# A change to a kernel

A Trainium2 kernel in raw Bass. Each change is traced through the code before it is run; then its result is given, and at the end why.

## The inputs

From the reference program:

~~~python
D_MODEL = 1024
BATCH = 1
SEQ = 1024
DEPTH = 2
RET_HEADS = 4
RET_DK = 128
RET_DV = 256
RET_CHUNK = 128
RET_THETA = 10000.0
DIL_HEADS = 8
DIL_HD = 64
DIL_PAIRS = ((128, 1), (512, 4), (2048, 16))
DIL_BLOCK = 128
ROPE_THETA = 500000.0
ROPE_DIMS = DIL_HD // 4
GDN_HEADS = 8
GDN_DK = 128
GDN_DV = 128
GDN_CHUNK = 64
GDN_CONV = 4
D_FF = 2816
FFN_CONV = 3
DN_ALPHA = (2.0 * DEPTH) ** 0.25
DN_BETA = (8.0 * DEPTH) ** -0.25
EPS = 1e-5
N_EVEN = (DEPTH + 1) // 2
N_ODD = DEPTH // 2
RET_QK_W = RET_HEADS * RET_DK
RET_V_W = RET_HEADS * RET_DV
DIL_W = DIL_HEADS * DIL_HD
EV_IN = 2 * RET_QK_W + 2 * RET_V_W + 3 * DIL_W
EV_MIX = RET_V_W + DIL_W
GDN_W = GDN_HEADS * GDN_DK
OD_IN = 4 * GDN_W + 2 * GDN_HEADS
kernel_name = "hybrid_retention_dilated_gdn_deepnorm"
F32 = jnp.float32
_drawn_inputs = setup_inputs
def setup_inputs(seed: int = 0) -> dict:
    key = jax.random.key(seed)
    ks = jax.random.split(key, 20)
    nrm = lambda kk, shape, scale: jax.random.normal(kk, shape, F32) * scale
    x = nrm(ks[0], (BATCH, SEQ, D_MODEL), 1.0)
    start = jax.random.randint(ks[1], (BATCH, 1), 0, 4096, dtype=jnp.int32)
    positions = start + jnp.arange(SEQ, dtype=jnp.int32)[None, :]
    ev_w_in = nrm(ks[2], (N_EVEN, D_MODEL, EV_IN), D_MODEL ** -0.5)
    ev_w_out = nrm(ks[3], (N_EVEN, EV_MIX, D_MODEL), EV_MIX ** -0.5 * DN_BETA)
    od_w_in = nrm(ks[4], (N_ODD, D_MODEL, OD_IN), D_MODEL ** -0.5)
    od_conv_w = nrm(ks[5], (N_ODD, GDN_CONV, 3 * GDN_W), GDN_CONV ** -0.5)
    od_a_log = jnp.log(jax.random.uniform(ks[6], (N_ODD, GDN_HEADS), F32, 1.0, 16.0))
    dt = jnp.exp(jax.random.uniform(ks[7], (N_ODD, GDN_HEADS), F32, math.log(1e-3), math.log(1e-1)))
    od_dt_bias = dt + jnp.log(-jnp.expm1(-dt))
    od_norm_w = 1.0 + nrm(ks[8], (N_ODD, GDN_DV), 0.02)
    od_w_out = nrm(ks[9], (N_ODD, GDN_W, D_MODEL), GDN_W ** -0.5 * DN_BETA)
    ffn_w_up = nrm(ks[10], (DEPTH, D_MODEL, 2 * D_FF), D_MODEL ** -0.5)
    ffn_conv_w = nrm(ks[11], (DEPTH, FFN_CONV, 2 * D_FF), FFN_CONV ** -0.5)
    ffn_conv_b = nrm(ks[12], (DEPTH, 2 * D_FF), 0.01)
    ffn_w_down = nrm(ks[13], (DEPTH, D_FF, D_MODEL), D_FF ** -0.5 * DN_BETA)
    ln1_g = 1.0 + nrm(ks[14], (DEPTH, D_MODEL), 0.02)
    ln1_b = nrm(ks[15], (DEPTH, D_MODEL), 0.01)
    ln2_g = 1.0 + nrm(ks[16], (DEPTH, D_MODEL), 0.02)
    ln2_b = nrm(ks[17], (DEPTH, D_MODEL), 0.01)
    return {"x": x, "positions": positions, "ev_w_in": ev_w_in, "ev_w_out": ev_w_out,
            "od_w_in": od_w_in, "od_conv_w": od_conv_w, "od_a_log": od_a_log,
            "od_dt_bias": od_dt_bias, "od_norm_w": od_norm_w, "od_w_out": od_w_out,
            "ffn_w_up": ffn_w_up, "ffn_conv_w": ffn_conv_w, "ffn_conv_b": ffn_conv_b,
            "ffn_w_down": ffn_w_down, "ln1_g": ln1_g, "ln1_b": ln1_b,
            "ln2_g": ln2_g, "ln2_b": ln2_b}
def setup_inputs(seed=0):
    import zlib
    import numpy as np
    out = dict(_drawn_inputs(seed))
    spreads = {}
    factors = {'od_norm_w': 24.525, 'ffn_conv_b': 8.0, 'ln1_b': 3.571, 'ln2_b': 3.768}
    for name, (base, spread) in spreads.items():
        noise = np.random.default_rng([zlib.crc32(name.encode()), seed]).standard_normal(out[name].shape)
        drawn = base * np.exp(spread * noise) if base else spread * noise
        out[name] = __import__('jax').numpy.asarray(drawn.astype(out[name].dtype))
    for name, factor in factors.items():
        out[name] = (out[name] * factor).astype(out[name].dtype)
    return out
~~~

## The kernel

This version passes the check below. Parts that the changes do not touch are left out, as marked.

~~~python
from contextlib import ExitStack
import numpy as np
import concourse.bass as bass
import concourse.mybir as mybir
from concourse.alu_op_type import AluOpType as ALU
P = 128
SEQ = 1024
D = 1024
TT = SEQ // P
KD = D // P
NB = 512
HALF_T = TT // 2
# ... lines 13 to 18 left out
EV_MIX = RET_HEADS * RET_DV + DIL_HEADS * DIL_HD
# ... lines 20 to 23 left out
KF = D_FF // P
# ... lines 25 to 34 left out
class Scope:
# ... lines 36 to 38 left out
    def sbuf(self, name, shape, dt=F32, side=None):
        return self.ctx.enter_context(self.nc.sbuf_tensor(f"{self.prefix}_{name}", shape, dt, side=side))
    def psum(self, name, shape, dt=F32):
        return self.ctx.enter_context(self.nc.psum_tensor(f"{self.prefix}_{name}", shape, dt))
    def sem(self, name):
        self.sems.append(self.nc.alloc_semaphore(name=f"{self.prefix}_{name}"))
        return self.sems[-1]
# ... lines 46 to 49 left out
def f32(ap):
    return ap.bitcast(F32)
# ... lines 52 to 57 left out
class Ahead:
    def __init__(self, sc, name, place, cuts, sources, n_in):
        self.place, self.sources = place, sources
# ... lines 61 to 69 left out
    def split_hi(self, act):
        hi, lo, raw = self.place
        for sem in self.w_in[:len(self.sources)]:
            act.wait_ge(sem, 16)
        for cut in self.cuts:
            act.copy(hi[:, cut], raw[:, cut]).then_inc(self.hi_ready, 1)
    def split_lo(self, dve):
        hi, lo, raw = self.place
        for i, cut in enumerate(self.cuts):
            dve.wait_ge(self.hi_ready, i + 1)
            dve.tensor_tensor(lo[:, cut], raw[:, cut], f32(hi[:, cut]), ALU.subtract).then_inc(self.lo_ready, 1)
def project_tokens(nc, name, xhi, xlo, w, n_tiles, out, x_dram=None, beside=None, func=ACT.Copy,
                   stored=None, first=None, places=None):
    with ExitStack() as ctx:
        sc = Scope(nc, ctx, name)
        w_raw = sc.sbuf("w_raw", [P, KD, NB])
# ... lines 86 to 94 left out
        hi_ready = first.hi_ready if first else sc.sem("hi_ready")
        lo_ready = first.lo_ready if first else sc.sem("lo_ready")
# ... lines 97 to 101 left out
        KH = KD // 2
        if x_dram is not None:
            x_raw = sc.sbuf("x_raw", [P, KD, SEQ])
# ... lines 105 to 112 left out
        block = ctx.enter_context(nc.Block())
        @block.sync
        def _(sp):
            def load_w(n, s):
                sp.wait_ge(lo_ready, KD * n + KH * (s + 1))
# ... lines 118 to 120 left out
            def load_x(h, k):
                sp.dma_start(x_raw[:, k, half(h)], x_dram[:, k, half(h)]).then_inc(x_in[h][k], 16)
# ... lines 123 to 137 left out
        def _(act):
# ... lines 139 to 141 left out
            def split_x(h, k):
                act.wait_ge(x_in[h][k], 16)
                act.copy(xhi[:, k, half(h)], x_raw[:, k, half(h)]).then_inc(x_hi_ready, 1)
            def split_hi(n, with_x=False, done=0):
                for k in range(done, KD):
                    if k % KH == 0:
                        act.wait_ge(w_in[k // KH], 16 * n + 16)
                    act.wait_ge(w_used, KD * n + k + 1)
                    act.copy(at(w_hi, k), w_raw[:, k]).then_inc(hi_ready, 1)
                    if with_x:
                        split_x(0, k)
# ... lines 153 to 180 left out
        def _(dve):
            def split_x(h, k):
                dve.wait_ge(x_hi_ready, h * KD + k + 1)
                dve.tensor_tensor(xlo[:, k, half(h)], x_raw[:, k, half(h)], f32(xhi[:, k, half(h)]),
                                  ALU.subtract).then_inc(x_lo_ready, 1)
            def split_lo(n, with_x=False, done=0):
                for k in range(done, KD):
                    dve.wait_ge(hi_ready, KD * n + k + 1)
                    dve.tensor_tensor(at(w_lo, k), w_raw[:, k], f32(at(w_hi, k)), ALU.subtract).then_inc(lo_ready, 1)
                    if with_x:
                        split_x(0, k)
# ... lines 192 to 204 left out
            def _(pool):
                other.run("pool", pool)
        @block.tensor
        def _(pe):
# ... lines 209 to 229 left out
                            other.run("pe_early", pe)
                        if first_tile and h == 0 and k == 2 and other:
                            other.run("pe_between", pe)
            pe.sem_inc(w_used, KD)
# ... lines 234 to 253 stand in the diff
        bank = acc[:].rearrange("p s g (f t) -> p (s g f) t", f=2)
        taps_in = sc.sem("taps_in")
        first_in, first_hi, first_lo = first.w_in[0], first.hi_ready, first.lo_ready
        raw_in = [sc.sem(f"raw_in{s}") for s in range(2)]
# ... lines 258 to 264 stand in the diff
        hi_done, lo_done = sc.sem("hi_done"), sc.sem("lo_done")
        prod_done = sc.sem("prod_done")
        u1_done, u2_done, u3_done, u4_done = (sc.sem(f"u{n}_done") for n in range(1, 5))
        c11_done, c12_done, c21_done, c22_done = (sc.sem(f"c{e}_done") for e in (11, 12, 21, 22))
        tap_done = sc.sem("tap_done")
        tap_added = sc.sem("tap_added")
# ... lines 271 to 276 stand in the diff
        whole_hi, whole_lo = ([place[part].rearrange("p (g k n) -> p g k n", g=2, k=KD) for place in places] for part in range(2))
        def slot(part, i):
            place, at = (places[0], i) if i < 3 else (places[1], i - 3)
            return place[part][:, at * KH * P:(at + 1) * KH * P].rearrange("p (k n) -> p k n", k=KH)
        def source(m, i):
            raw = w_raw[:, m % 2]
            return (raw[:, 0, chunks[0]], sums[:, 1], sums[:, 0], sums[:, 2], raw[:, 0, chunks[1]], sums[:, 3],
                    raw[:, 1, chunks[1]])[i]
        def operand(i):
            def quarter(k, t):
                return [x[:, chunks[k], toks[t]] for x in (xhi, xlo)]
            def difference(n):
                return [x[:, n] for x in (t_hi, t_lo)]
# ... lines 290 to 299 stand in the diff
        @block.sync
        def _(sp):
            def load_raw(j):
                sp.dma_start(w_raw[:, j % 2], w[j]).then_inc(raw_in[j % 2], 16)
            def store_h(j):
                sp.wait_ge(h_done, j + 1)
                sp.dma_start(h_dram[j], h[:, j % 2]).then_inc(h_stored[j % 2], 16)
            load_raw(1)
            sp.dma_start(taps[:], taps_dram).then_inc(taps_in, 16)
            load_raw(2)
            sp.wait_ge(first_lo, 2)
            load_raw(3)
            for m in range(W):
                store_h(m)
                if m + 2 < W:
                    sp.wait_ge(lo_done, ORDER * (m + 1))
                    load_raw(m + 4)
            sp.wait_ge(prod_done, ORDER * (W - 1) + 3)
            following.load(sp)
            store_h(KF - 2)
            store_h(KF - 1)
        @block.tensor
        def _(pe):
            def whole(j, cuts):
                pe.wait_ge(first_lo, j + 1)
                done = {(g, f): 0 for g in range(2) for f in range(2)}
                for n, (g, f, ks) in enumerate(cuts):
# ... lines 327 to 332 left out
                    if n == 1 and j == 1:
                        mm.then_inc(early_done, 1)
                    if n in (len(cuts) - 3, len(cuts) - 1):
                        mm.then_inc(whole_done, 1)
            def product(m, i):
                pe.wait_ge(lo_done, ORDER * m + i + 1)
# ... lines 339 to 357 left out
                if i == 1 and m == 0:
                    pe.wait_ge(t_lo_done, 3 * KH)
                if i == 2 and m == 0:
                    pe.wait_ge(t_lo_done, 4 * KH)
                hi, lo = operand(i)
# ... lines 363 to 367 left out
            whole(1, [(g, 1, range(KH)) for g in range(2)]
                  + [(0, 0, range(KD)), (0, 1, range(KH, KD)), (1, 0, range(KD)), (1, 1, range(KH, KD))])
            for m in range(W):
                for i in range(ORDER):
                    product(m, i)
        @block.scalar
        def _(act):
# ... lines 375 to 392 stand in the diff
                if i in (1, 2, 3, 5):
                    act.wait_ge(sums_done, 4 * m + {2: 1, 1: 2, 3: 3, 5: 4}[i])
                if m > 0:
                    act.wait_ge(prod_done, ORDER * (m - 1) + i + 1)
                else:
                    act.wait_ge(whole_done, 2 if i < 3 else 4)
                act.copy(slot(0, i), source(m, i)).then_inc(hi_done, 1)
            def keep_first(m):
                act.wait_ge(prod_done, ORDER * m + 1)
                if m > 0:
                    act.wait_ge(c11_done, m)
                act.copy(u1[:], result(m, 0)).then_inc(u1_done, 1)
            def last_tap(j, g):
                if j < PLAIN:
                    act.wait_ge(evicted, 2 * j + g + 1)
                elif g == 0:
                    act.wait_ge(c11_done, j - PLAIN + 1)
                    act.wait_ge(c12_done, j - PLAIN + 1)
                else:
                    act.wait_ge(c22_done, j - PLAIN + 1)
                    act.wait_ge(c21_done, j - PLAIN + 1)
                if j > 0:
                    act.wait_ge(h_done, j)
                act.activation(conv[:, g], c[:, g], ACT.Identity, bias=tap(j, g, FFN_CONV),
                               scale=tap(j, g, FFN_CONV - 1)).then_inc(tap_done, 1)
# ... lines 418 to 437 stand in the diff
            for i in range(3, ORDER):
                split_hi(0, i)
            for m in range(W):
                more = m + 1 < W
                keep_first(m)
                if more:
                    split_hi(m + 1, 0)
                silu(m + PLAIN - 1)
# ... lines 446 to 448 left out
                if more:
                    split_hi(m + 1, 4)
                    split_hi(m + 1, 5)
                else:
                    following.split_hi(act)
                last_tap(m + PLAIN, 0)
                if more:
                    split_hi(m + 1, 6)
                last_tap(m + PLAIN, 1)
            silu(LAST)
# ... lines 459 to 483 stand in the diff
                dve.wait_ge(raw_in[m % 2], 16 * (m // 2) + (16 if m % 2 == 0 else 32))
                if m > 0:
                    dve.wait_ge(lo_done, ORDER * (m - 1) + 6)
                else:
                    dve.wait_ge(t_lo_done, 4 * KH)
                dve.tensor_tensor(sums[:, 0], a21, a22, ALU.add).then_inc(sums_done, 1)
                dve.wait_ge(sums_done, 4 * m + 1)
                dve.tensor_tensor(sums[:, 1], sums[:, 0], a11, ALU.subtract).then_inc(sums_done, 1)
                dve.tensor_tensor(sums[:, 2], a11, a21, ALU.subtract).then_inc(sums_done, 1)
                dve.wait_ge(sums_done, 4 * m + 2)
                dve.tensor_tensor(sums[:, 3], a12, sums[:, 1], ALU.subtract).then_inc(sums_done, 1)
            def split_lo(m, i):
                dve.wait_ge(hi_done, ORDER * m + i + 1)
                if i == 5:
                    dve.wait_ge(sums_done, 4 * m + 4)
                dve.tensor_tensor(slot(1, i), source(m, i), f32(slot(0, i)), ALU.subtract).then_inc(lo_done, 1)
            def add_u2(m):
                dve.wait_ge(prod_done, ORDER * m + 2)
# ... lines 502 to 506 left out
            def add_u4(m):
                dve.wait_ge(prod_done, ORDER * m + 3)
# ... lines 509 to 513 left out
            def add_c22(m):
                dve.wait_ge(prod_done, ORDER * m + 4)
                dve.wait_ge(u4_done, m + 1)
                dve.wait_ge(up_done, m + PLAIN)
                dve.tensor_tensor(c[:, 1, toks[1]], result(m, 3), u4[:], ALU.add).then_inc(c22_done, 1)
# ... lines 519 to 522 left out
            def add_c11(m):
                dve.wait_ge(prod_done, ORDER * m + 5)
                dve.wait_ge(gate_done, 2 * (m + PLAIN) - 1)
                dve.tensor_tensor(c[:, 0, toks[0]], result(m, 4), u1[:], ALU.add).then_inc(c11_done, 1)
            def add_c12(m):
                dve.wait_ge(prod_done, ORDER * m + 6)
                dve.tensor_tensor(c[:, 0, toks[1]], result(m, 5), u4[:], ALU.add).then_inc(c12_done, 1)
            def add_c21(m):
                dve.wait_ge(prod_done, ORDER * m + 7)
                dve.wait_ge(u3_done, m + 1)
                dve.tensor_tensor(c[:, 1, toks[0]], result(m, 6), u3[:], ALU.add).then_inc(c21_done, 1)
            def other_taps(j, g):
                dve.wait_ge(tap_done, 2 * j + g + 1)
                dve.scalar_tensor_tensor(out=conv[:, g, 1:SEQ], in0=c[:, g, 0:SEQ - 1], scalar=tap(j, g, 1),
                                         in1=conv[:, g, 1:SEQ], op0=ALU.mult, op1=ALU.add).then_inc(tap_added, 1)
                dve.wait_ge(tap_added, 2 * j + g + 1)
                last = dve.scalar_tensor_tensor(out=conv[:, g, 2:SEQ], in0=c[:, g, 0:SEQ - 2], scalar=tap(j, g, 0),
                                                in1=conv[:, g, 2:SEQ], op0=ALU.mult, op1=ALU.add)
                last.then_inc(gate_done if g == 0 else up_done, 1)
# ... lines 542 to 566 stand in the diff
                j = m + PLAIN
                if more:
                    add_sources(m + 1)
                other_taps(j - 1, 0)
                add_u2(m)
                if more:
                    split_lo(m + 1, 0)
# ... lines 574 to 587 left out
                if more:
                    split_lo(m + 1, 4)
                    split_lo(m + 1, 5)
                add_c21(m)
                if more:
                    split_lo(m + 1, 6)
# ... lines 594 to 618 stand in the diff
        w_hi, w_lo = (part.rearrange("p (s n) -> p s n", s=2) for part in place[:2])
        if a_dram is not None:
            a_raw = sc.sbuf("a_raw", [P, 2, HALF])
            a_in = [sc.sem(f"a_in{s}") for s in range(2)]
        a_hi = sc.sbuf("a_hi", [P, 2, HALF], F32R)
# ... lines 624 to 633 left out
        w_in = first.w_in if first else [sc.sem(f"w_in{s}") for s in range(2)]
# ... lines 635 to 637 left out
        hi_ready = first.hi_ready if first else sc.sem("hi_ready")
        lo_ready = first.lo_ready if first else sc.sem("lo_ready")
# ... lines 640 to 647 left out
        shifted = sc.sem("shifted")
        nmr_done = sc.sem("nmr_done")
        normed = sc.sem("normed")
        scaled = sc.sem("scaled")
# ... lines 652 to 657 stand in the diff
        def sums(t):
            return acc[:, t % HALF_T].rearrange("p b n -> p (b n)")
        def a_part(k, s, hf):
            if a_dram is not None:
                return a_raw[:, s]
            return a[:, ds(k, 1), hf * HALF:(hf + 1) * HALF].rearrange("p a t -> p (a t)")
        def beside(t):
            return t > HALF_T and t % 2 == 1
        def wait_finished(eng, t):
            if beside(t):
                eng.wait_ge(finished[1], (t - HALF_T) // 2 + 1)
            else:
                eng.wait_ge(finished[0], t + 1 if t <= HALF_T else HALF_T + (t - HALF_T) // 2 + 1)
        def turned_ps(t):
            return sums(t).rearrange("p (k t) -> p k t", t=P)
        block = ctx.enter_context(nc.Block())
        @block.sync
        def _(sp):
# ... lines 676 to 678 left out
            def load(step, k, s, hf):
                sp.wait_ge(lo_ready, 2 * step + 2)
                sp.dma_start(w_raw[:, s], w[ds(k, 1)].rearrange("a p n -> (a p) n")).then_inc(w_in[s], 16)
# ... lines 682 to 685 left out
            if a_dram is not None:
                for s in range(2):
                    sp.wait_ge(a_stored[s], 16)
# ... lines 689 to 694 left out
            if a_dram is not None:
                for s in range(2):
                    sp.wait_ge(a_stored[s], 16 * KP)
# ... lines 698 to 714 left out
        def _(act):
            if first:
                for s in range(2):
# ... lines 718 to 720 left out
                    act.copy(a_hi[:, s], a_part(s, s, 0)).then_inc(hi_ready, 1)
            for hf in range(2):
                with act.Fori(1 if first and hf == 0 else 0, KP) as i:
                    for s in range(2):
                        step = hf * k_tiles + 2 * i + s
                        act.wait_ge(step_done, step + 1)
                        if a_dram is not None:
                            act.wait_ge(a_in[s], 16 * (hf * KP + i) + 16)
                        act.copy(a_hi[:, s], a_part(2 * i + s, s, hf)).then_inc(hi_ready, 1)
                        act.wait_ge(w_in[s], 16 * (hf * KP + i) + 16)
                        act.copy(w_hi[:, s], w_raw[:, s]).then_inc(hi_ready, 1)
            if following:
                following.split_hi(act)
# ... lines 734 to 739 stand in the diff
            else:
                for t in range(TT):
                    if t in (2, 4):
# ... lines 743 to 748 stand in the diff
            def products(step, s, hf, opening, last):
                if first and opening and hf == 0:
                    pe.wait_ge(lo_ready, 7)
                else:
                    pe.wait_ge(lo_ready, 2 * step + 6)
                for t in range(HALF_T):
# ... lines 755 to 774 left out
            if hi is not None:
                for t in range(TT):
                    wait_finished(pe, t)
                    if t < HALF_T:
# ... lines 779 to 784 stand in the diff
        @block.vector
        def _(dve):
            dve.sem_inc(lo_ready, 4)
            dve.memset(power[:], -0.5).then_inc(power_set, 1)
            def split_lo(hf, k, s):
                step = hf * k_tiles + k
                dve.wait_ge(hi_ready, 2 * step + 1)
                dve.tensor_tensor(a_lo[:, s], a_part(k, s, hf), f32(a_hi[:, s]), ALU.subtract).then_inc(lo_ready, 1)
                dve.wait_ge(hi_ready, 2 * step + 2)
                dve.tensor_tensor(w_lo[:, s], w_raw[:, s], f32(w_hi[:, s]), ALU.subtract).then_inc(lo_ready, 1)
            def add_resid(t):
                hf = t // HALF_T
                if t % HALF_T < HALF_T - 1:
                    dve.wait_ge(tile_done, (HALF_T - 1) * hf + t % HALF_T + 1)
# ... lines 799 to 808 left out
            def centre(t):
                dve.wait_ge(moments, t + 1)
                dve.scalar_tensor_tensor(out=y[:, t], in0=y[:, t], scalar=mean_var[:, t, 0:1], in1=gain_b[:],
                                         op0=ALU.subtract, op1=ALU.mult).then_inc(centred, 1)
            def finish(t):
                dve.wait_ge(centred, t + 1 if t <= HALF_T else HALF_T + (t - HALF_T) // 2 + 1)
# ... lines 815 to 817 left out
            def turned_lo(t):
                if hi is not None:
                    tok = slice(t * P, (t + 1) * P)
                    dve.wait_ge(hi_copied, t + 1)
                    dve.tensor_tensor(lo[:, :, tok], turned_ps(t), f32(hi[:, :, tok]), ALU.subtract).then_inc(lo_copied, 1)
            if first:
                for s in range(2):
                    dve.wait_ge(hi_ready, s + 3)
                    dve.tensor_tensor(a_lo[:, s], a_part(s, s, 0), f32(a_hi[:, s]), ALU.subtract).then_inc(lo_ready, 1)
# ... lines 827 to 861 left out
        def _(pool):
            pool.wait_ge(power_set, 1)
            for t in range(TT):
# ... lines 865 to 868 left out
                if beside(t):
                    pool.wait_ge(rstd_ready, 2 * t + 2)
                    pool.tensor_tensor(shift[:, (t - HALF_T) // 2], mean_var[:, t, 0:1], rstd[:, t], ALU.mult).then_inc(shifted, 1)
                    pool.wait_ge(shifted, (t - HALF_T) // 2 + 1)
# ... lines 873 to 947 left out
    return mask.astype(np.float32), np.concatenate([xi, zeta], 1).astype(np.float32), [float(x) for x in np.exp(P * lg)]
# ... lines 949 to 967 left out
        sc = Scope(nc, ctx, "ret")
# ... lines 969 to 987 left out
        bank = sc.psum("bank", [P, 8, NB])
# ... lines 989 to 1018 left out
        block = ctx.enter_context(nc.Block())
        @block.sync
        def _(sp):
            sp.dma_start(mask[:], mask_dram).then_inc(consts_in, 16)
            sp.dma_start(factor[:], factor_dram).then_inc(consts_in, 16)
            def load_qk(n, s):
                sp.dma_start(qk[:, s], hp[ds(n * P, P), 0:2 * W]).then_inc(qk_in[s], 16)
                sp.dma_start(small[:, s], hp[ds(n * P, P), B0:B0 + NBH * DIL_HD]).then_inc(qk_in[s], 16)
            def load_vg(n, s):
                sp.dma_start(vg[:, s], hp[ds(n * P, P), V0:V0 + 2 * H * RET_DV]).then_inc(vg_in[s], 16)
            def body(n, s):
                sp.wait_ge(o_done, n + 1)
                sp.wait_ge(gate_ready, n + 1)
                load_vg(n + 1, 1 - s)
            load_qk(0, 0)
            load_qk(1, 1)
            load_vg(0, 0)
            with sp.Fori(0, TT // 2 - 1) as i:
                for s in range(2):
                    body(2 * i + s, s)
            body(TT - 2, 0)
# ... lines 1040 to 1235 left out
def dilated(nc, hp, masks, ident, parts, q_t, k_t, a):
# ... lines 1237 to 1241 left out
    with ExitStack() as ctx:
        sc = Scope(nc, ctx, "dil")
# ... lines 1244 to 1255 left out
        top = sc.sbuf("top", [P, 2, H])
        weight = sc.sbuf("weight", [P, 2, 3, H])
        inverse = sc.sbuf("inverse", [P, 2, H, 1])
        bank = sc.psum("bank", [P, 8, NB])
# ... lines 1260 to 1290 left out
        block = ctx.enter_context(nc.Block())
# ... lines 1292 to 1433 left out
        def _(dve):
# ... lines 1435 to 1452 left out
            def differences(t):
                peaks = gathered[:, :, t, :, PEAK]
                if t == 0:
                    dve.wait_ge(gather_in[0], 16)
                    dve.wait_ge(gather_in[1], 16)
                if t == 2:
                    dve.wait_ge(gather_in[2], 16)
                dve.wait_ge(o_copied, 2 * (TILE0 + t) + 2)
                dve.wait_ge(peak_copied, TILE0 + t + 1)
                dve.tensor_tensor(top[:, t % 2], peaks[:, 0], peaks[:, 1], ALU.max).then_inc(topped, 1)
                dve.wait_ge(topped, 2 * t + 1)
                dve.tensor_tensor(top[:, t % 2], top[:, t % 2], peaks[:, 2], ALU.max).then_inc(topped, 1)
                dve.wait_ge(topped, 2 * t + 2)
                if t > 1:
                    dve.wait_ge(scaled, t - 1)
                dve.tensor_tensor(weight[:, t % 2], peaks, top[:, t % 2].unsqueeze(1).broadcast_to([P, 3, H]), ALU.subtract
                                  ).then_inc(diff, 1)
            def sums(t):
# ... lines 1471 to 1507 left out
        def _(pool):
            for u in range(TILE0):
                if u > 1:
                    pool.wait_ge(scores_done, 2 * u - 2)
                pool.tensor_copy(q_u[:, u % 2], branch_columns(q_t, *units[u])).then_inc(packed, 1)
                pool.tensor_copy(k_u[:, u % 3], branch_columns(k_t, *units[u])).then_inc(packed, 1)
            for t in range(TT):
                pool.wait_ge(weighed, t + 1)
                pool.tensor_tensor(gathered[:, :, t], gathered[:, :, t],
                                   weight[:, t % 2].unsqueeze(3).broadcast_to([P, 3, H, DIL_OUT]), ALU.mult).then_inc(scaled, 1)
                pool.wait_ge(inverted, t + 1)
                pool.tensor_tensor(y[:, t], total[:, t % 2, :, 0:DIL_HD], inverse[:, t % 2].broadcast_to([P, H, DIL_HD]),
                                   ALU.mult).then_inc(y_done, 1)
def conv_tokens(nc, name, xhi, xlo, w, taps_dram, ident, n_tiles, feat, out, sumsq, first, place, following):
    QK, Q = 2 * GDN_HEADS, GDN_HEADS
    with ExitStack() as ctx:
        sc = Scope(nc, ctx, name)
        w_raw = sc.sbuf("w_raw", [P, 2, KD, P])
        w_hi, w_lo = (part.rearrange("p (s k n) -> p s k n", s=2, k=KD) for part in place[:2])
        conv = sc.sbuf("conv", [P, 2, SEQ])
# ... lines 1528 to 1532 left out
        taps_in = sc.sem("taps_in")
# ... lines 1534 to 1544 left out
        block = ctx.enter_context(nc.Block())
# ... lines 1546 to 1548 left out
        def _(sp):
            sp.dma_start(taps[:], taps_dram).then_inc(taps_in, 16)
            for j in range(2, n_tiles):
                sp.wait_ge(lo_ready, j - 1)
                sp.dma_start(w_raw[:, j % 2], w[j]).then_inc(w_in[j % 2], 16)
                if j == 3:
                    following.load(sp)
                if 0 <= j - 3 < QK:
                    sp.wait_ge(silu_done, j - 2)
                    sp.dma_start(feat[j - 3], conv[:, (j - 3) % 2]).then_inc(feat_stored[(j - 3) % 2], 16)
            for s in range(2):
                sp.wait_ge(feat_stored[s], 16 * (QK // 2))
# ... lines 1561 to 1588 left out
        def _(act):
            def split_hi(j):
                act.wait_ge(w_in[j % 2], 16 * (j // 2) + 16)
                if j > 1:
                    act.wait_ge(prod_done, j - 1)
                act.copy(w_hi[:, j % 2], w_raw[:, j % 2]).then_inc(hi_ready, 1)
# ... lines 1595 to 1627 left out
        def _(dve):
            def split_lo(j):
                dve.wait_ge(hi_ready, j + 1)
                dve.tensor_tensor(w_lo[:, j % 2], w_raw[:, j % 2], f32(w_hi[:, j % 2]), ALU.subtract).then_inc(lo_ready, 1)
            dve.wait_ge(taps_in, 16)
            for j in range(n_tiles):
                s = j % 2
                dve.wait_ge(tap_done, j + 1)
                for back in range(1, GDN_CONV):
                    if back > 1:
                        dve.wait_ge(tap_added, 2 * j + back - 1)
                    dve.scalar_tensor_tensor(out=conv[:, s, back:SEQ], in0=acc[:, s, 0:SEQ - back],
                                             scalar=tap(j, GDN_CONV - 1 - back), in1=conv[:, s, back:SEQ],
                                             op0=ALU.mult, op1=ALU.add
                                             ).then_inc(tap_added if back < GDN_CONV - 1 else acc_free, 1)
                if j + 2 < n_tiles:
                    split_lo(j + 2)
                elif j + 2 == n_tiles:
                    following.split_lo(dve)
def project_decay(sc, lent, xhi, xlo, w_dram, a_log, dt_bias, upper, ident, gates, sumsq, gc_rows):
    H = GDN_HEADS
    beta, g, gc, exp_rest, exp_all, c, cc, k_len, q_eps = gates
    w_raw = sc.sbuf("w_raw", [P, KD, 2 * H])
# ... lines 1651 to 1661 left out
    sums, whole = (lent[1][:, i * TT * H:(i + 1) * TT * H] for i in range(2))
# ... lines 1663 to 1698 left out
    def split_hi(act):
        act.wait_ge(loaded, 48)
        act.copy(w_hi[:], w_raw[:]).then_inc(split, 1)
# ... lines 1702 to 1724 left out
    def split_lo(dve):
        dve.wait_ge(split, 1)
        dve.tensor_tensor(w_lo[:], w_raw[:], f32(w_hi[:]), ALU.subtract).then_inc(split, 1)
# ... lines 1728 to 1772 left out
BLK = P // 2
def delta_constants():
# ... lines 1775 to 1777 left out
    first = -((r // 2 == j // 2) & (r < j)).astype(np.float32)
# ... lines 1779 to 1784 left out
def delta_rule(nc, feat, kv, gc_rows, gate_dram, norm_w, first_dram, joins_dram, upper, ident, gates, gate_stored, a, following):
# ... lines 1786 to 1791 left out
    with ExitStack() as ctx:
        sc = Scope(nc, ctx, "gdn")
# ... lines 1794 to 1819 left out
        hidden = sc.sbuf("hidden", [P, P])
        first = sc.sbuf("first", [P, 2, BLK])
# ... lines 1822 to 1826 left out
        bank = sc.psum("bank", [P, 8, NB])
# ... lines 1828 to 1858 left out
        block = ctx.enter_context(nc.Block())
# ... lines 1860 to 2242 left out
        def _(pool):
            def cut_decay(m):
# ... lines 2245 to 2248 left out
                pool.tensor_tensor(decay[:], gc_row[:, m % 2], heads(hidden[:]), ALU.add).then_inc(decay_cut, 1)
            def diagonals(m):
                if m > 0:
                    pool.wait_ge(start_done, m)
                pool.tensor_tensor(first_c[:], heads(first[:, 0]), per_head(cc[:, m], BLK), ALU.mult).then_inc(diag_done, 1)
                pool.tensor_tensor(unit_c[:], heads(first[:, 1]), per_head(c[:, m], BLK), ALU.mult).then_inc(diag_done, 1)
# ... lines 2255 to 2325 left out
def build(nc, t, out):
# ... lines 2327 to 2334 left out
    hidden = dram("hidden", [KF, P, SEQ])
    x1, x2, x3 = (dram(f"x{i}", [SEQ, D]) for i in (1, 2, 3))
# ... lines 2337 to 2339 left out
        sc = Scope(nc, ctx, name)
        return [sc.sbuf(part, [P, KD, SEQ], F32R, side="right") for part in ("hi", "lo")]
    def weight_place(ctx, name):
        with ExitStack() as shared:
            raw = Scope(nc, shared, name).sbuf("raw", [P, 2 * D], side="right")
        sc = Scope(nc, ctx, name)
        lo, hi = (sc.sbuf(part, [P, 2 * D], F32R, side="right") for part in ("lo", "hi"))
        return [hi, lo, raw]
    def first_rows(top, name, w, place):
        return Ahead(top, name, place, 2, [k_rows(w)[s] for s in range(2)], 2)
    def first_up(top, name, w, place):
        return Ahead(top, name, place, 1, [w[0].rearrange("p g k n -> p (g k n)")], 1)
    with ExitStack() as top_ctx:
        top = Scope(nc, top_ctx, "top")
# ... lines 2354 to 2357 left out
        gate_stored = [top.sem(f"gate_stored{s}") for s in range(2)]
        h_stored = [[top.sem(f"h{layer}_stored{s}") for s in range(2)] for layer in range(2)]
        ident = top.sbuf("ident", [P, P])
# ... lines 2361 to 2363 left out
        with ExitStack() as x_ctx:
            with ExitStack() as ctx:
                with ExitStack() as inner:
# ... lines 2367 to 2373 left out
                    mixed = Scope(nc, ctx, "even").sbuf("mixed", [P, EV_MIX // P, SEQ])
                    turned_ctx = ctx.enter_context(ExitStack())
                    dil = Scope(nc, turned_ctx, "even_dil")
                    dil_q, dil_k = (dil.sbuf(name, [P, DIL_HEADS // 2, SEQ]) for name in ("q", "k"))
                    _, _, chunk_decay = retention_constants()
                    retention(nc, hp, t["ret_mask"], t["ret_factor"], chunk_decay, ident, cos, sin, mixed, dil_q, dil_k)
                dilated(nc, hp, t["dil_masks"], ident, parts, dil_q, dil_k, mixed)
                turned_ctx.close()
                one, two = weight_place(places_ctx, "one"), weight_place(places_ctx, "two")
# ... lines 2383 to 2391 stand in the diff
            place.sbuf("rest_of_h", [P, KF - 2 * KD, SEQ])
            qkv_first = Ahead(top, "odd_qkv", one, 2, [t["od_w_qkv"][j].rearrange("p k n -> p (k n)") for j in range(2)], 2)
            gate_first = Ahead(top, "odd_gate", two, KD // 2,
                               [t["od_w_gate"][0, :, 0:KD // 2].rearrange("p k n -> p (k n)")], 2)
            project_out(nc, "ffn0_down", None, KF, k_rows(t["ffn_down0"]), x1, t["ln2_g"][0:1], t["ln2_b"][0:1],
                        ident, x2, x2_hi, x2_lo, place=two, first=down_first, following=qkv_first,
                        a_dram=hidden, a_stored=h_stored[0])
            conv_tokens(nc, "odd_qkv", x2_hi, x2_lo, t["od_w_qkv"], t["od_taps"], ident, 3 * GDN_W // P, feat, kv, sumsq,
# ... lines 2400 to 2405 left out
        one = weight_place(top_ctx, "three")
        out_first = first_rows(top, "odd_out", t["od_w_out"], one)
        with ExitStack() as next_h_ctx:
            with ExitStack() as x_ctx:
                with ExitStack() as ctx:
                    mixed = Scope(nc, ctx, "odd").sbuf("mixed", [P, KD, SEQ])
                    delta_rule(nc, feat, kv, gc_rows, gate, t["od_norm_w"], t["delta_first"], t["delta_joins"], upper, ident,
                               gates, gate_stored, mixed, out_first)
                    two = weight_place(next_h_ctx, "four")
# ... lines 2415 to 2423 stand in the diff
    with ExitStack() as ctx:
        loaded = Scope(nc, ctx, "const").sem("loaded")
        block = ctx.enter_context(nc.Block())
        @block.sync
        def _(sp):
            for dst, src in pairs:
                sp.dma_start(dst[:], src).then_inc(loaded, 16)
            sp.wait_ge(loaded, 16 * len(pairs))
# ... lines 2432 to 2474 left out
~~~

## The check

Each version is built for the chip and then run in the instruction-level simulator with its race detector on. The run must end, and the outputs must be finite and agree with the reference within bounds. A version can fail by a data race, a semaphore race, a deadlock, NaN or inf, wrong values, a read of memory that it has not written, or a refusal by the build. The simulator fills memory that was never written with NaN and refuses most reads of bytes that still belong to an earlier tile.

## Change 1, to the kernel above

~~~diff
--- before.py
+++ after.py
@@ -234,20 +234,19 @@
             products(0, True)
             with pe.Fori(1, n_tiles) as n:
                 products(n, False)
-def ffn_up(nc, name, xhi, xlo, w, taps_dram, h_dram, h_stored, first, places, following):
+def ffn_up(nc, name, xhi, xlo, x_raw, w_raw, w, taps_dram, h_dram, h_stored, first, places, following):
     KH = KD // 2
     PLAIN = 2
     ORDER = 7
     LAST = KF - 1
     with ExitStack() as ctx:
         sc = Scope(nc, ctx, name)
-        w_raw = sc.sbuf("w_raw", [P, 2, 2, KD, P])
-        sums = sc.sbuf("sums", [P, 4, KH, P])
+        if w_raw is None:
+            w_raw = sc.sbuf("w_raw", [P, 2, 2, KD, P])
+        c, conv, h = (x_raw[:, 2 * n:2 * n + 2] for n in range(3))
+        sums = x_raw[:, 6:8].rearrange("p a (k n) -> p (a k) n", n=P).rearrange("p (i k) n -> p i k n", k=KH)
         t_hi = sc.sbuf("t_hi", [P, 3, KH, HALF], F32R)
         t_lo = sc.sbuf("t_lo", [P, 3, KH, HALF], F32R)
-        c = sc.sbuf("c", [P, 2, SEQ])
-        conv = sc.sbuf("conv", [P, 2, SEQ])
-        h = sc.sbuf("h", [P, 2, SEQ])
         u1, u2, u3, u4 = (sc.sbuf(f"u{n}", [P, HALF]) for n in range(1, 5))
         taps = sc.sbuf("taps", [P, KF, 2, FFN_CONV + 1])
         acc = sc.psum("acc", [P, 2, 2, SEQ])
@@ -258,7 +257,6 @@
         whole_done = sc.sem("whole_done")
         early_done = sc.sem("early_done")
         evicted = sc.sem("evicted")
-        x_summed = sc.sem("x_summed")
         t_summed = sc.sem("t_summed")
         t_hi_done, t_lo_done = sc.sem("t_hi_done"), sc.sem("t_lo_done")
         sums_done = sc.sem("sums_done")
@@ -271,6 +269,7 @@
         gate_done = sc.sem("gate_done")
         up_done = sc.sem("up_done")
         h_done = sc.sem("h_done")
+        SUMMED = (2, 1, 3)
         W = KF - PLAIN
         toks = [slice(0, HALF), slice(HALF, SEQ)]
         chunks = [slice(0, KH), slice(KH, KD)]
@@ -290,10 +289,8 @@
             return (quarter(0, 0), difference(0), quarter(0, 1), difference(1), quarter(1, 0), quarter(1, 1), difference(2))[i]
         def result(m, i):
             return bank[:, (ORDER * m + i) % 8]
-        def pieces(k):
-            if k % 2 == 0:
-                return [sums[:, n].rearrange("p k n -> p (k n)") for n in range(4)]
-            return [h[:, n // 2, toks[n % 2]] for n in range(4)]
+        def piece(n, k):
+            return x_raw[:, (KH + k, k, k, KH + k)[n], toks[(1, 0, 1, 0)[n]]]
         def tap(j, part, n):
             return taps[:, j, part, n:n + 1]
         block = ctx.enter_context(nc.Block())
@@ -375,18 +372,20 @@
             def evict(j):
                 for g in range(2):
                     act.wait_ge(whole_done, 2 * j + g + 1)
-                    if j > 0:
+                    if j == 0:
+                        act.wait_ge(t_lo_done, 4 * KH)
+                    else:
                         if g == 0:
                             act.wait_ge(gate_done, 2 * j - 1)
                         else:
                             act.wait_ge(up_done, j)
                     act.copy(c[:, g], acc[:, j, g]).then_inc(evicted, 1)
             def differences_hi(k, n):
-                act.wait_ge(t_summed, 3 * k + 3)
-                act.copy(t_hi[:, n, k], pieces(k)[n + 1]).then_inc(t_hi_done, 1)
+                act.wait_ge(t_summed, 4 * k + SUMMED[n])
+                act.copy(t_hi[:, n, k], piece(n + 1, k)).then_inc(t_hi_done, 1)
             def first_difference_hi(k):
-                act.wait_ge(t_summed, 3 * KH + k + 1)
-                act.copy(xhi[:, k, toks[1]], pieces(k)[1]).then_inc(t_hi_done, 1)
+                act.wait_ge(t_summed, 4 * k + 4)
+                act.copy(xhi[:, k, toks[1]], piece(0, k)).then_inc(t_hi_done, 1)
             def split_hi(m, i):
                 if i == 0:
                     act.wait_ge(raw_in[m % 2], 16 * (m // 2) + (16 if m % 2 == 0 else 32))
@@ -418,20 +417,23 @@
             def silu(j):
                 act.wait_ge(gate_done, 2 * j + 1)
                 act.activation(conv[:, 0], conv[:, 0], ACT.Silu).then_inc(gate_done, 1)
-            act.wait_ge(raw_in[1], 16)
-            act.copy(whole_hi[1], w_raw[:, 1]).then_inc(first_hi, 1)
-            act.wait_ge(taps_in, 16)
             for k in range(KH):
                 for n in range(3):
                     differences_hi(k, n)
+                if k == 1:
+                    act.wait_ge(raw_in[1], 16)
+                    act.copy(whole_hi[1], w_raw[:, 1]).then_inc(first_hi, 1)
+            act.wait_ge(taps_in, 16)
+            act.wait_ge(early_done, 1)
+            for k in range(KH):
+                first_difference_hi(k)
             evict(0)
+            split_hi(0, 0)
             for g in range(2):
                 last_tap(0, g)
+            for i in range(1, 3):
+                split_hi(0, i)
             silu(0)
-            for k in range(KH):
-                first_difference_hi(k)
-            for i in range(3):
-                split_hi(0, i)
             evict(1)
             for g in range(2):
                 last_tap(1, g)
@@ -459,25 +461,22 @@
         @block.vector
         def _(dve):
             def differences(k):
-                dve.wait_ge(x_summed, 4 * k + 4)
-                f22, f11, f12, f21 = pieces(k)
+                f22, f11, f12, f21 = (piece(n, k) for n in range(4))
                 dve.tensor_tensor(f12, f22, f12, ALU.subtract).then_inc(t_summed, 1)
-                dve.wait_ge(t_summed, 3 * k + 1)
+                dve.wait_ge(t_summed, 4 * k + 1)
                 dve.tensor_tensor(f11, f12, f11, ALU.add).then_inc(t_summed, 1)
-                dve.wait_ge(t_summed, 3 * k + 2)
+                dve.wait_ge(t_summed, 4 * k + 2)
                 dve.tensor_tensor(f21, f21, f11, ALU.subtract).then_inc(t_summed, 1)
+                dve.tensor_tensor(f22, f22, f11, ALU.subtract).then_inc(t_summed, 1)
             def differences_lo(k):
-                dve.wait_ge(t_summed, 3 * k + 3)
                 for n in range(3):
+                    dve.wait_ge(t_summed, 4 * k + SUMMED[n])
                     dve.wait_ge(t_hi_done, 3 * k + n + 1)
-                    dve.tensor_tensor(t_lo[:, n, k], pieces(k)[n + 1], f32(t_hi[:, n, k]), ALU.subtract).then_inc(t_lo_done, 1)
-            def first_difference(k):
-                dve.wait_ge(x_summed, 4 * KH + 2 * k + 2)
-                _, f11, f12, _ = pieces(k)
-                dve.tensor_tensor(f11, f12, f11, ALU.subtract).then_inc(t_summed, 1)
+                    dve.tensor_tensor(t_lo[:, n, k], piece(n + 1, k), f32(t_hi[:, n, k]), ALU.subtract
+                                      ).then_inc(t_lo_done, 1)
             def first_difference_lo(k):
                 dve.wait_ge(t_hi_done, 3 * KH + k + 1)
-                dve.tensor_tensor(xlo[:, k, toks[1]], pieces(k)[1], f32(xhi[:, k, toks[1]]), ALU.subtract).then_inc(t_lo_done, 1)
+                dve.tensor_tensor(xlo[:, k, toks[1]], piece(0, k), f32(xhi[:, k, toks[1]]), ALU.subtract).then_inc(t_lo_done, 1)
             def add_sources(m):
                 raw = w_raw[:, m % 2]
                 a11, a12, a21, a22 = raw[:, 0, chunks[0]], raw[:, 0, chunks[1]], raw[:, 1, chunks[0]], raw[:, 1, chunks[1]]
@@ -542,25 +541,28 @@
             def gate_up(j):
                 dve.wait_ge(gate_done, 2 * j + 2)
                 dve.wait_ge(up_done, j + 1)
-                if j < PLAIN:
-                    dve.wait_ge(t_lo_done, 4 * KH)
-                else:
+                if j >= PLAIN:
                     dve.wait_ge(h_stored[j % 2], 16 * (j // 2))
                 dve.tensor_tensor(h[:, j % 2], conv[:, 0], conv[:, 1], ALU.mult).then_inc(h_done, 1)
-            dve.wait_ge(first_hi, 2)
-            dve.tensor_tensor(whole_lo[1], w_raw[:, 1], f32(whole_hi[1]), ALU.subtract).then_inc(first_lo, 1)
+            differences(0)
+            for k in range(1, KH):
+                differences(k)
+                differences_lo(k - 1)
+                if k == 2:
+                    dve.wait_ge(first_hi, 2)
+                    dve.tensor_tensor(whole_lo[1], w_raw[:, 1], f32(whole_hi[1]), ALU.subtract).then_inc(first_lo, 1)
+            differences_lo(KH - 1)
+            for k in range(KH):
+                first_difference_lo(k)
             dve.wait_ge(taps_in, 16)
-            for k in range(KH):
-                differences(k)
-                differences_lo(k)
+            split_lo(0, 0)
+            add_sources(0)
+            for i in range(1, 3):
+                split_lo(0, i)
             for g in range(2):
                 other_taps(0, g)
-            for k in range(KH):
-                first_difference(k)
-                first_difference_lo(k)
             gate_up(0)
-            add_sources(0)
-            for i in range(ORDER):
+            for i in range(3, ORDER):
                 split_lo(0, i)
             for m in range(W):
                 more = m + 1 < W
@@ -594,25 +596,8 @@
             for g in range(2):
                 other_taps(LAST, g)
             gate_up(LAST)
-        @block.gpsimd
-        def _(pool):
-            def join_x(k, quarters):
-                for n, (kh, t) in quarters:
-                    pool.tensor_tensor(pieces(k)[n], f32(xhi[:, kh * KH + k, toks[t]]), f32(xlo[:, kh * KH + k, toks[t]]), ALU.add
-                                       ).then_inc(x_summed, 1)
-            for k in range(KH):
-                if k > 1:
-                    pool.wait_ge(t_lo_done, 3 * (k - 1))
-                join_x(k, ((0, (1, 1)), (1, (0, 0)), (2, (0, 1)), (3, (1, 0))))
-            pool.wait_ge(early_done, 1)
-            for k in range(KH):
-                if k < 2:
-                    pool.wait_ge(t_lo_done, 3 * (k + 3))
-                else:
-                    pool.wait_ge(t_lo_done, 3 * KH + k - 1)
-                join_x(k, ((1, (0, 0)), (2, (0, 1))))
 def project_out(nc, name, a, k_tiles, w, resid, gain, bias, ident, out, hi=None, lo=None, place=None,
-                first=None, following=None, a_dram=None, a_stored=None):
+                first=None, following=None, a_dram=None, a_stored=None, raw=None):
     with ExitStack() as ctx:
         sc = Scope(nc, ctx, name)
         w_raw = sc.sbuf("w_raw", [P, 2, D])
@@ -652,6 +637,7 @@
         turned = sc.sem("turned")
         hi_copied = sc.sem("hi_copied")
         lo_copied = sc.sem("lo_copied")
+        raw_copied = sc.sem("raw_copied")
         stored = sc.sem("stored")
         KP = k_tiles // 2
         PEELED = 8
@@ -734,6 +720,9 @@
             def norm_beside(t):
                 act.wait_ge(nmr_done, (t - HALF_T) // 2 + 1)
                 act.activation(y[:, t], y[:, t], ACT.Identity, bias=shift[:, (t - HALF_T) // 2], scale=rstd[:, t]).then_inc(normed, 1)
+            def keep_raw(t):
+                act.wait_ge(lo_copied, t + 1)
+                act.copy(raw[:, :, t * P:(t + 1) * P], turned_ps(t)).then_inc(raw_copied, 1)
             if hi is None:
                 norm_beside(HALF_T + 1)
                 norm_beside(HALF_T + 3)
@@ -743,6 +732,10 @@
                         norm_beside(HALF_T + t - 1)
                     act.wait_ge(turned, t + 1)
                     act.copy(hi[:, :, t * P:(t + 1) * P], turned_ps(t)).then_inc(hi_copied, 1)
+                    if raw is not None and t > 0:
+                        keep_raw(t - 1)
+                if raw is not None:
+                    keep_raw(TT - 1)
         @block.tensor
         def _(pe):
             pe.sem_inc(step_done, 2)
@@ -779,6 +772,8 @@
                         pe.wait_ge(summed, HALF_T + t + 1)
                     else:
                         pe.wait_ge(lo_copied, t - HALF_T + 1)
+                        if raw is not None:
+                            pe.wait_ge(raw_copied, t - HALF_T + 1)
                     for k in range(KD):
                         mm = pe.transpose(turned_ps(t)[:, k], y[:, t, k * P:(k + 1) * P], ident[:])
                     mm.then_inc(turned, 1)
@@ -2383,9 +2378,11 @@
                 up_first = first_up(top, "ffn0_up", t["ffn_up0"], two)
                 hi, lo = split_operand(x_ctx, "ffn0_x")
                 project_out(nc, "even_out", mixed, EV_MIX // P, k_rows(t["ev_w_out"]), t["x"],
-                            t["ln1_g"][0:1], t["ln1_b"][0:1], ident, x1, hi, lo, place=one, following=up_first)
-            down_first = first_rows(top, "ffn0_down", t["ffn_down0"], two)
-            ffn_up(nc, "ffn0_up", hi, lo, t["ffn_up0"], t["ffn_taps0"], hidden, h_stored[0], up_first, (two, one), down_first)
+                            t["ln1_g"][0:1], t["ln1_b"][0:1], ident, x1, hi, lo, place=one, following=up_first,
+                            raw=mixed[:, 0:KD])
+                down_first = first_rows(top, "ffn0_down", t["ffn_down0"], two)
+                w_raw = mixed[:, KD:].rearrange("p a (b n) -> p (a b) n", n=P).rearrange("p (s g k) n -> p s g k n", s=2, g=2)
+                ffn_up(nc, "ffn0_up", hi, lo, mixed[:, 0:KD], w_raw, t["ffn_up0"], t["ffn_taps0"], hidden, h_stored[0], up_first, (two, one), down_first)
         with ExitStack() as x2_ctx:
             place = Scope(nc, x2_ctx, "odd_x")
             x2_hi, x2_lo = (place.sbuf(part, [P, KD, SEQ], F32R) for part in ("hi", "lo"))
@@ -2415,9 +2412,9 @@
                     up_first = first_up(top, "ffn1_up", t["ffn_up1"], two)
                     hi, lo = split_operand(x_ctx, "ffn1_x")
                     project_out(nc, "odd_out", mixed, KD, k_rows(t["od_w_out"]), x2, t["ln1_g"][1:2], t["ln1_b"][1:2],
-                                ident, x3, hi, lo, place=one, first=out_first, following=up_first)
-                down_first = first_rows(top, "ffn1_down", t["ffn_down1"], two)
-                ffn_up(nc, "ffn1_up", hi, lo, t["ffn_up1"], t["ffn_taps1"], hidden, h_stored[1], up_first, (two, one), down_first)
+                                ident, x3, hi, lo, place=one, first=out_first, following=up_first, raw=mixed[:])
+                    down_first = first_rows(top, "ffn1_down", t["ffn_down1"], two)
+                    ffn_up(nc, "ffn1_up", hi, lo, mixed[:], None, t["ffn_up1"], t["ffn_taps1"], hidden, h_stored[1], up_first, (two, one), down_first)
             project_out(nc, "ffn1_down", None, KF, k_rows(t["ffn_down1"]), x3, t["ln2_g"][1:2], t["ln2_b"][1:2],
                         ident, out, place=two, first=down_first, a_dram=hidden, a_stored=h_stored[1])
 def load_constants(nc, pairs):
~~~

### Trace

1. Hunks in order.
- `ffn_up` signature and buffers: `c`, `conv`, `h`, `sums` become views of `x_raw` (rows 0:2, 2:4, 4:6, 6:8). `w_raw` is lent, or allocated when `None`.
- Semaphores: `x_summed` goes and `SUMMED = (2, 1, 3)` comes. `pieces` becomes `piece`, indexing `x_raw`.
- Scalar: `evict(0)` waits `t_lo_done`. `differences_hi` and `first_difference_hi` use strides of 4, and the start sequence is reordered.
- Vector: `differences` gains a fourth op, `first_difference` goes, `gate_up` loses a wait for j < 2, and the start is reordered.
- The GpSimd block of `ffn_up` is removed.
- `project_out`: `raw`, `raw_copied` and `keep_raw` are added, with a PE wait on `raw_copied`.
- `build`: `mixed` is lent as `raw` and `x_raw`. In layer 0, rows KD: become `w_raw`. Both `ffn_up` calls move inside `ctx`.

2. Shapes. `EV_MIX // P` is (1024 + 512) / 128 = 12 rows, so `mixed[:, KD:]` has 4 x 1024 = 4096 floats, which equals 2·2·8·128. `sums` takes 2 x 1024 floats as 16 x 128, then 4 x 4 x 128, as before. Per partition, layer 0 trades 16 KiB `w_raw`, 8 `sums` and 24 of `c`, `conv`, `h` for 48 KiB of `mixed`. Layer 1 trades 32 for 32. The footprint does not grow.

3. Algebra. `piece(0..3, k)` gives x22, x11, x12, x21. The ops give f12 = x22−x12, f11 = x22−x12+x11, f21 = x21−f11 and f22 = x22−f11 = x12−x11. The old first difference was `f12 - f11` on fresh values, also x12−x11. `t_hi` n=0,1,2 reads pieces 1,2,3, ready at counts 2,1,3. That matches `SUMMED`, and the fourth is ready at `4 * k + 4`. Could f12 be overwritten before its low part is read? Nothing later in `differences` writes it.

4. `keep_raw`. It waits `lo_copied >= t+1`, so the Vector read of that bank pair is over. PE for t=4 waits `raw_copied` 1 before writing the same pair, and t=7 waits 4. ACT at t=1 copies hi 1, then `keep_raw(0)`, needing only `turned_lo(0)`, which waits `hi_copied` 1. PE needs nothing from ACT for t=0..3. The rest of the Vector order is left out, and no printed line shows a cycle. `raw` aliases the operand `a`: ACT's own reads are earlier and Vector has waited for them on `hi_ready`, and the Vector `a_lo` reads precede `turned_lo`, which `keep_raw` waits for.

5. Start of `ffn_up`, deadlock question. DVE: differences 0, 1, lo(0) needs `t_hi_done` 3; differences 2, lo(1) needs 6; then `first_hi` 2. ACT supplies k=0 and k=1, then `whole_hi[1]`, which needs only the load. DVE gives `first_lo` 2, and PE can run the first two cuts of `whole(1)` and raise `early_done`. ACT then finishes k=2,3, waits `early_done` and runs the first differences. DVE's four waits 13..16 are met, so `t_lo_done` reaches 16 and `evict(0)` proceeds. No cycle.

6. Is overwriting `xhi[:, k, toks[1]]` safe? The readers in `whole(1)` are its first two cuts (f=1, chunks 0:KH), closed by `early_done`. The `xlo` write follows through `t_hi_done` 13..16.

7. Continuing: ACT `evict(0)` g=0,1 and `split_hi(0, 0)` (`whole_done` 2), so `hi_done` is 1. DVE `split_lo(0, 0)`, `add_sources(0)`. ACT `last_tap(0, g)`, then `split_hi(0, 1)` on `sums_done` 2. DVE splits, then `other_taps(0, g)` with `tap_done` 1 and 2 already raised. `silu(0)` gets `gate_done` 1, `gate_up(0)` gets 2, and `evict(1)` gets `gate_done` 1 and `up_done` 1. `last_tap(1, 0)` gets `h_done` 1. `split_hi(0, 3..6)` follow, and DVE takes them after `gate_up(0)`. It closes.

8. Aliases inside. `c` is first written in `evict(0)` after `t_lo_done` 16, which implies all the `x_raw` reads. `conv` follows on ACT. `sums` is written by `add_sources(0)` after its own `t_lo_done` wait. `h` is written in `gate_up(0)` after `gate_done` 2, which descends from `evict(0)`, so the removed wait is covered. Middle trips are unchanged, and `h_stored[j % 2]` guards reuse of `h`.

9. Who waits for the final stores of `h`? `store_h(KF - 2)` and `store_h(KF - 1)` are the last lines on sync. `gate_up(20)` and `gate_up(21)` wait 160, covering stores through 18 and 19. So the DMA reads of `h` for j=20 and 21 may be in flight when `ffn_up` ends. The next stage waits only `a_stored[s] >= 16` before early operand loads, and 16·KP = 176 later. By the Trainium skill's DMA page, only the full completion count orders a DMA, not the queue.

10. So the new address of `h` matters. Old offsets in the left scratch: `w_raw` 0–16 KiB, `sums` to 24, `t_hi` to 48, `t_lo` to 72, `c` to 80, `conv` to 88, `h` 88–96. New: `h` at 16–24 KiB from the base of `mixed`.

11. Layer 0: after `ctx`, `x2_hi` takes 0–32 KiB. It is written only by the end-stage turns, after loads behind the 16·KP wait. This is ordered.

12. Layer 1: `mixed` sits at the left base of `next_h_ctx`, since the `place` tensors and `split_operand` use side="right". After `ctx` closes, `ffn1_down` allocates from that base: `w_raw` [P,2,D] 0–8, `a_raw` 8–12, `a_hi` 12–16. The next tensors are in omitted lines; `a_lo`, of 4 KiB, would be natural at 16–20, exactly `h[:, 0]`. The first `a_lo` write follows `a_in`, behind only `a_stored` 16. That write would not be behind the full count that covers the store of j=20. In the old layout 88–96 lay well past these small buffers plus the 32 KiB `y`, so nothing early need have touched it.

13. Does the block's end close it? No printed line waits for those DMAs at block exit, while `conv_tokens` writes its own `feat_stored` waits. The allocation order after `a_hi` is unseen, yet 16–24 KiB must hold some live tensor of `project_out`, since `y` and `a_lo` remain to be placed.

14. Weighing: arithmetic, counts, start order and space all hold. The standing fault is the tail of `h`, now under early scratch of `ffn1_down`, with two stores not awaited. The forecast is a data race there; the uncertainty is the unseen allocation order and any drain at block end.

Verdict before the run: it fails with a data race (chance of passing: 42 in 100).

### Result

The version passed the check. It also gave the right result on a Trainium2 chip.

## Why change 1 passed

A near version failed with a data race:

~~~text
PsumBankConflict: PSUM bank conflict (core 0): DVE READ(even_out_acc) and the earlier Activation READ(even_out_acc) both use PSUM bank 0, partitions 0-31, and nothing orders them: the earlier instruction is Activation instruction #513 and engine DVE is only synchronized with Activation instructions through #512.
Prior Instruction I-4614 : ACT TensorCopy out=[dt.float32@even_mixed_set:[[12288, 128], [1024, 8], [1, 128]]] in=[dt.float32@even_out_acc_set:[[4096, 128], [1, 1024]]]  update:S[even_out_raw_copied]++1
[cut]
~~~

From that version to this one:

~~~diff
--- before.py
+++ after.py
@@ -270,5 +270,5 @@
         up_done = sc.sem("up_done")
         h_done = sc.sem("h_done")
-        SUMMED = (1, 2, 3)
+        SUMMED = (2, 1, 3)
         W = KF - PLAIN
         toks = [slice(0, HALF), slice(HALF, SEQ)]
@@ -383,5 +383,5 @@
             def differences_hi(k, n):
                 act.wait_ge(t_summed, 4 * k + SUMMED[n])
-                act.copy(t_hi[:, n, k], piece((2, 1, 3)[n], k)).then_inc(t_hi_done, 1)
+                act.copy(t_hi[:, n, k], piece(n + 1, k)).then_inc(t_hi_done, 1)
             def first_difference_hi(k):
                 act.wait_ge(t_summed, 4 * k + 4)
@@ -473,5 +473,5 @@
                     dve.wait_ge(t_summed, 4 * k + SUMMED[n])
                     dve.wait_ge(t_hi_done, 3 * k + n + 1)
-                    dve.tensor_tensor(t_lo[:, n, k], piece((2, 1, 3)[n], k), f32(t_hi[:, n, k]), ALU.subtract
+                    dve.tensor_tensor(t_lo[:, n, k], piece(n + 1, k), f32(t_hi[:, n, k]), ALU.subtract
                                       ).then_inc(t_lo_done, 1)
             def first_difference_lo(k):
@@ -721,4 +721,7 @@
                 act.wait_ge(nmr_done, (t - HALF_T) // 2 + 1)
                 act.activation(y[:, t], y[:, t], ACT.Identity, bias=shift[:, (t - HALF_T) // 2], scale=rstd[:, t]).then_inc(normed, 1)
+            def keep_raw(t):
+                act.wait_ge(lo_copied, t + 1)
+                act.copy(raw[:, :, t * P:(t + 1) * P], turned_ps(t)).then_inc(raw_copied, 1)
             if hi is None:
                 norm_beside(HALF_T + 1)
@@ -730,6 +733,8 @@
                     act.wait_ge(turned, t + 1)
                     act.copy(hi[:, :, t * P:(t + 1) * P], turned_ps(t)).then_inc(hi_copied, 1)
-                    if raw is not None:
-                        act.copy(raw[:, :, t * P:(t + 1) * P], turned_ps(t)).then_inc(raw_copied, 1)
+                    if raw is not None and t > 0:
+                        keep_raw(t - 1)
+                if raw is not None:
+                    keep_raw(TT - 1)
         @block.tensor
         def _(pe):
~~~

The riskiest place is the extra PSUM read added to `project_out`. After ACT copies `turned_ps(t)` into `hi`, Vector reads the same banks in `turned_lo(t)`, released by `dve.wait_ge(hi_copied, t + 1)`. A second ACT read there needs an order against Vector's.

The near version issued the raw copy straight after the `hi` copy. Its message names ACT #513, updating `even_out_raw_copied`, against a DVE read of bank 0, with DVE synchronized only through #512. The DVE read is likely `turned_lo(0)`, and #512 likely the `hi` copy. The skill's PSUM page says that two engines reading one bank and quadrant together collide, reads included.

Here `act.wait_ge(lo_copied, t + 1)` opens `keep_raw`, so ACT's second read follows Vector's. Running it one tile late does not block: PE's tile 4 needs `raw_copied` 1, which `keep_raw(0)` gives during ACT's t = 1, and tile 7 needs 4, given during t = 4. The PE wait on `raw_copied` stops an overwrite before the raw copy. ACT's wait on `turned` and Vector's on `hi_copied` then order the bank's next use.

In `ffn_up`, `evict(0)` waits `t_lo_done` 16 before `c` replaces the raw rows, and `SUMMED = (2, 1, 3)` matches pieces 1, 2 and 3. The `SUMMED` edit is more than a renumbering. In the near version `t_hi[:, 0]` held piece 2, x22−x12, and `t_hi[:, 1]` held piece 1, while `operand` still gave `difference(0)` to product 1 and `difference(1)` to product 3. Those two products would have had each other's operands, a wrong-values fault that the race message does not report. With `piece(n + 1, k)` each slot again holds the difference that it held before the change, and the counts follow.

The trace in hindsight. Step 12 went wrong after "`a_lo`, of 4 KiB, would be natural at 16–20": it took an early write, ahead of the store's full count, for a race. It guessed an address and turned it into the verdict. Step 13 then said that 16–24 KiB "must hold some live tensor", as if live meant touched early.

The printed code separates the two. `y` is 32 KiB, and `add_resid` waits `tile_done`, after a half's products over all k tiles. The last operand loads come behind `sp.wait_ge(a_stored[s], 16 * KP)`, which is 176 and covers the stores of j = 20 and 21. So a `y` placed there and first written behind that wait would be ordered, and only an early-written tensor could race. None was shown to lie there. The detector passed, so it saw no unordered access; which placement or ordering achieves that is not pinned by any run.

Steps 9 and 10 recount correctly: the last `gate_up` waits are 160, and `h` moves to 16–24 KiB from `mixed`. Step 4 reached the real risk and closed it, without weighing it as the riskiest access. Step 3 rightly matched `SUMMED` to pieces 1, 2 and 3, but did not check which product takes each difference; that pairing is what the near version had swapped.

To carry over. When a change adds a second read of a PSUM tile on one engine while another engine also reads it, check for a wait ordering the two reads, and that the tile's next writer waits for both. When a buffer is moved onto lent memory, claim a race with the next stage only after showing which access reaches those bytes before the covering wait.
